# A change to a kernel

A Trainium2 kernel in raw Bass for eight cores. Each change is traced through the code before it is run; then its result is given, and at the end why.

## The inputs

From the reference program:

~~~python
D_MODEL = 1024
BATCH = 8
SEQ = 4096
DEPTH = 1
N_META = 16
BLOCK = 128
WINDOW = 128
HEAD_DIM = 64
A_HEADS = D_MODEL // 256
A_V_DIM = 2 * HEAD_DIM
A_WIDTH = A_HEADS * A_V_DIM
B_HEADS = D_MODEL // 128
B_KV_HEADS = max(1, B_HEADS // 4)
B_GROUP = B_HEADS // B_KV_HEADS
B_WIDTH = B_HEADS * HEAD_DIM
D_FF = -(-8 * D_MODEL // (3 * 256)) * 256
EPS = 1e-6
QA_W = A_HEADS * 2 * HEAD_DIM
KA_W = A_HEADS * 2 * HEAD_DIM
VA_W = A_WIDTH
QB_W = B_WIDTH
KB_W = B_KV_HEADS * HEAD_DIM
VB_W = B_KV_HEADS * HEAD_DIM
GATE_W = D_MODEL
PROJ_W = QA_W + KA_W + VA_W + QB_W + KB_W + VB_W + 2 * GATE_W
def setup_inputs(seed: int = 0) -> dict:
    key = jax.random.key(seed)
    ks = jax.random.split(key, 20)
    def w(k, shape, fan_in):
        return jax.random.normal(k, shape, jnp.float32) * (fan_in ** -0.5)
    def gain(k, shape):
        return 1.0 + 0.02 * jax.random.normal(k, shape, jnp.float32)
    return {
        "x": jax.random.normal(ks[0], (BATCH, SEQ, D_MODEL), jnp.float32),
        "meta_tokens": jax.random.normal(ks[1], (N_META, D_MODEL), jnp.float32),
        "norm_mix": gain(ks[2], (DEPTH, D_MODEL)),
        "w_in": w(ks[3], (DEPTH, D_MODEL, PROJ_W), D_MODEL),
        "lambda_q1": 0.1 * jax.random.normal(ks[4], (DEPTH, HEAD_DIM), jnp.float32),
        "lambda_k1": 0.1 * jax.random.normal(ks[5], (DEPTH, HEAD_DIM), jnp.float32),
        "lambda_q2": 0.1 * jax.random.normal(ks[6], (DEPTH, HEAD_DIM), jnp.float32),
        "lambda_k2": 0.1 * jax.random.normal(ks[7], (DEPTH, HEAD_DIM), jnp.float32),
        "subln_gain": gain(ks[8], (DEPTH, A_V_DIM)),
        "sink_logits": 0.5 * jax.random.normal(ks[9], (DEPTH, B_HEADS), jnp.float32),
        "w_branch_a": w(ks[10], (DEPTH, A_WIDTH, D_MODEL), A_WIDTH),
        "w_branch_b": w(ks[11], (DEPTH, B_WIDTH, D_MODEL), B_WIDTH),
        "w_out": w(ks[12], (DEPTH, D_MODEL, D_MODEL), D_MODEL),
        "norm_ffn": gain(ks[13], (DEPTH, D_MODEL)),
        "w_ff_gate": w(ks[14], (DEPTH, D_MODEL, D_FF), D_MODEL),
        "w_ff_up": w(ks[15], (DEPTH, D_MODEL, D_FF), D_MODEL),
        "w_ff_down": w(ks[16], (DEPTH, D_FF, D_MODEL), D_FF),
        "norm_final": gain(ks[17], (D_MODEL,)),
    }
~~~

## The kernel

This version passes the check below. Parts that the changes do not touch are left out, as marked.

~~~python
import numpy as np
import ml_dtypes
import concourse.bass as bass
import concourse.mybir as mybir
from concourse.bass_utils import run_bass_kernel_spmd
F32 = mybir.dt.float32
BF16 = mybir.dt.bfloat16
AF = mybir.ActivationFunctionType
ALU = mybir.AluOpType
AX = mybir.AxisListType
D = 1024
SEQ = 4096
NMETA = 16
L = SEQ + NMETA
DFF = 2816
PROJ_W = 4352
EPS = 1e-6
LAMBDA_INIT = 0.8 - 0.6 * 1.0
SLOPE_A = [2.0 ** (-2.0 * (i + 1)) for i in range(4)]
SLOPE_B = [2.0 ** (-1.0 * (i + 1)) for i in range(8)]
NEG = -8.0 * 30000.0 * 16.0
THR = 60.0
HEADS = (3, 2, 1, 0)
NW = 9
UNITS = 42
SBUF_LO, SBUF_HI = 16512, 229344
class Arena:
    def __init__(self, nc, base, limit):
        self.nc = nc
        self.off = base
        self.limit = limit
        self.n = 0
    def alloc(self, name, shape, dt):
        nbytes = int(np.prod(shape[1:])) * (2 if dt == BF16 else 4)
        o = (self.off + 63) // 64 * 64
        assert o + nbytes <= self.limit, (name, o, nbytes, self.limit)
        self.off = o + nbytes
        self.n += 1
        return self.nc.alloc_sbuf_tensor_at(f"{name}_{self.n}", list(shape), dt, offset=o)
def make_consts():
    kl = np.arange(128, dtype=np.float64)[:, None]
    cst = np.zeros((128, 288), np.float64)
    for h in range(4):
# ... lines 44 to 47 left out
        for qb in range(4):
            cst[:, 256 + h * 4 + qb] = np.exp(-s * (128.0 * qb + kl[:, 0]))
            cst[:, 272 + h * 4 + qb] = np.exp(-s * (511.0 - 128.0 * qb - kl[:, 0]))
    dist = np.abs(np.arange(896, dtype=np.float64)[None, :] - 384.0 - kl)
    bw = np.zeros((128, 3, 4, 128), np.float64)
    ql = np.arange(128, dtype=np.float64)[None, :]
    for r in range(4):
        s = 8.0 * SLOPE_B[r]
# ... lines 56 to 62 left out
def first_order():
    jobs, order = [], []
    def job(kind, t, i, on):
        jobs.append(dict(j=len(jobs), kind=kind, t=t, i=i, on=on))
        order.append(("job", jobs[-1]))
    for kb in range(5):
        order.append(("turn", kb))
    for t in range(8):
        for h in range(4):
            job("K", t, h, "v")
        if t < 7:
            order.append(("turn", 5 + 4 * t))
        job("KB", t, 0, "v")
        for i in range(4):
            job("V", t, i, "v")
            job("VB", t, i, "a")
            if i in (1, 3) and t < 7:
                order.append(("turn", 6 + 4 * t + i // 2))
        for h in range(4):
            job("Q", t, h, "a")
        if t < 7:
            order.append(("turn", 8 + 4 * t))
        for r in range(4):
            job("QB", t, r, "a")
# ... lines 87 to 93 left out
    for jb in jobs:
        count[jb["on"]] += 1
        jb["done"] = count[jb["on"]]
    return jobs, order, count
def attention_items():
    tiles = []
    n = grp = nbias = 0
    for T in range(8):
        items = []
        for hi, h in enumerate(HEADS):
            slope = SLOPE_A[h]
            below = [j for j in range(0, 4 * T) if slope * (128.0 * (4 * T - j - 1) + 1.0) < THR]
            above = [j for j in range(4 * T + 4, 32) if slope * (128.0 * (j - 4 * T - 4) + 1.0) < THR]
            groups = [("below", below), ("diag", [-1, 4 * T, 4 * T + 1, 4 * T + 2, 4 * T + 3]), ("above", above)]
            groups = [g for g in groups if g[1]]
            for gi, (gname, blocks) in enumerate(groups):
                for bi, blk in enumerate(blocks):
                    items.append(dict(br="A", n=n, T=T, h=h, kv=T * 4 + hi, gname=gname, blk=blk, first=(bi == 0),
                                      last=(bi == len(blocks) - 1), first_group=(gi == 0),
                                      last_group=(gi == len(groups) - 1), grp=grp, rows=16 if blk < 0 else 128,
                                      bias=(gname == "diag" and blk >= 0), nb=nbias,
                                      head_start=(gi == 0 and bi == 0), tile_start=(hi == 0 and gi == 0 and bi == 0)))
                    n += 1
                    nbias += 1 if items[-1]["bias"] else 0
                grp += 1
        for i in range(4 * T, 4 * T + 4):
            kinds = [(-1, -1)] + ([(0, i - 1)] if i > 0 else []) + [(1, i)] + ([(2, i + 1)] if i < 31 else [])
            for ti, (ty, j) in enumerate(kinds):
                items.append(dict(br="B", n=n, T=T, i=i, ty=ty, blk=j, first=(ti == 0), last=(ti == len(kinds) - 1),
                                  grp=grp, rows=16 if ty < 0 else 128, bias=(ty >= 0), nb=nbias, head_start=False,
                                  tile_start=False))
                n += 1
                nbias += 1 if ty >= 0 else 0
            grp += 1
        items[-1]["tile_end"] = True
        tiles.append(items)
    return tiles
def kv_range(T, h):
    slope = SLOPE_A[h]
    blocks = ([j for j in range(0, 4 * T) if slope * (128.0 * (4 * T - j - 1) + 1.0) < THR] + list(range(4 * T, 4 * T + 4))
              + [j for j in range(4 * T + 4, 32) if slope * (128.0 * (j - 4 * T - 4) + 1.0) < THR])
    return min(blocks), max(blocks) + 1
def gate_chunks():
    for t in range(8):
        for f in range(8):
            for br in range(2):
                for part in range(2):
                    yield 4, ("G", t, f, br, part)
def post_chunks(T):
    yield 12, ("gap",)
    for f in range(8):
        for br in range(2):
            yield 4, ("Y", T, f, br)
    yield 12, ("gap",)
    for blk in range(4):
        for half in range(2):
            yield 4, ("W", T, blk, half, 0)
            yield 4, ("W", T, blk, half, 1)
            if half == 0 and blk > 0:
                yield 0, ("rs", T, blk - 1)
        yield 0, ("sq", T, blk)
        if blk >= 2:
            yield 3, ("tr", T, blk - 2)
    yield 8, ("gap",)
    yield 0, ("rs", T, 3)
    yield 3, ("tr", T, 2)
    yield 10, ("gap",)
    yield 3, ("tr", T, 3)
    yield 8, ("gap",)
    for f in range(22):
        for sel in range(2):
            for part in range(2):
                yield 4, ("gu", T, f, sel, part)
    for half in range(2):
        for blk in range(4):
            for k in range(6):
                yield 4 if k < 5 else 2, ("dn", T, half, blk, k)
                if half == 1 and blk > 0 and k == 0:
                    yield 0, ("fsq", T, blk - 1)
                if half == 1 and blk > 0 and k == 3:
                    yield 0, ("fo", T, blk - 1)
    yield 0, ("fsq", T, 3)
    yield 0, ("fo", T, 3)
def ring_job(step):
    k = step[0]
    if k == "G":
        return step[:4], step[4] == 0, step[4] == 1
    if k == "W":
        return step[:4], step[4] == 0, step[4] == 1
    if k == "gu":
        return step[:4], step[4] == 0, step[4] == 1
    if k == "dn":
        return step[:4], step[4] == 0, step[4] == 5
    if k in ("Y", "tr", "yt", "bt"):
        return step, True, True
    return None, False, False
def second_order(tiles):
    steps = []
    waiting = []
    prev = None
    for T in range(9):
        items = tiles[T] if T < 8 else []
        chunks = list(gate_chunks()) if T == 0 else list(post_chunks(T - 1))
        weight = [1.0 + (1.2 if it["bias"] else 0.0) + (0.6 if it["last"] else 0.0) for it in items]
        total = sum(c for c, _ in chunks)
        tail = 6 if T == 0 else 2
        head = sum(weight[:len(weight) - tail]) if items else 1.0
        done, upto, pos = 0.0, 0.0, 0
        def put(step):
            k = step[0]
            if waiting and (k not in ("gu", "dn", "W", "G") or (k == "gu" and step[3] == 0 and step[4] == 0)
                            or (k == "dn" and step[4] == 0) or (k in ("W", "G") and step[4] == 0 and step[3] == 0)
                            or waiting[0][0] == "fin"):
                steps.append(waiting.pop(0))
            if k != "gap":
                steps.append(step)
        for ii, it in enumerate(items):
            steps.append(("s", it))
            if prev is not None:
                steps.append(("v", prev))
                if prev["br"] == "A" and prev["last"] and prev["last_group"]:
                    waiting += [("fin", prev["T"], prev["h"], k) for k in range(5)] + [("yt", prev["T"], prev["h"])]
                elif prev["br"] == "B" and prev["last"]:
                    waiting.append(("bt", prev["T"], prev["i"]))
            prev = it
            upto += weight[ii]
            goal = total * min(1.0, upto / head)
            before = pos
            while pos < len(chunks) and done + chunks[pos][0] / 2 <= goal:
                if chunks[pos][1][0] == "Y" and chunks[pos][1][2:] == (0, 0):
                    steps.extend(waiting)
                    waiting.clear()
                put(chunks[pos][1])
                done += chunks[pos][0]
                pos += 1
            if pos == before and waiting:
                steps.append(waiting.pop(0))
        if T == 8 or not items:
            if prev is not None:
                steps.append(("v", prev))
                waiting.append(("bt", prev["T"], prev["i"]))
                prev = None
            steps.extend(waiting)
            waiting.clear()
        while pos < len(chunks):
            put(chunks[pos][1])
            pos += 1
        if T == 0:
            steps.append(("gates_done",))
    return steps
def ring_tables(steps):
    jobs = {}
    for st in steps:
        name, first, last = ring_job(st)
        if name is not None and first:
            jobs[name] = dict(j=len(jobs))
    na = nv = 0
    for st in steps:
        name, first, last = ring_job(st)
        if name is None or not last:
            continue
        if name[0] == "G":
            na += 1
            jobs[name]["free"] = ("a", na)
        elif name[0] == "gu" and name[3] == 0:
            continue
        elif name[0] == "gu":
            jobs[("gu", name[1], name[2], 0)]["free"] = ("v", nv + 1)
            jobs[name]["free"] = ("v", nv + 2)
            nv += 2
        else:
            nv += 1
            jobs[name]["free"] = ("v", nv)
    by_number = {jb["j"]: jb for jb in jobs.values()}
    return jobs, by_number
def build_nc():
    nc = bass.Bass("TRN2", target_bir_lowering=False)
    def din(name, shape, dt=F32):
        return nc.dram_tensor(name, list(shape), dt, kind="ExternalInput").ap()
    x = din("x", [SEQ, D])
    meta = din("meta_tokens", [NMETA, D])
    w_in = din("w_in", [D, PROJ_W])
    w_ba = din("w_branch_a", [512, D])
    w_bb = din("w_branch_b", [512, D])
    w_out = din("w_out", [D, D])
    w_g = din("w_ff_gate", [D, DFF])
    w_u = din("w_ff_up", [D, DFF])
    w_d = din("w_ff_down", [DFF, D])
    n_mix = din("norm_mix", [D])
    n_ffn = din("norm_ffn", [D])
    n_fin = din("norm_final", [D])
    lam_in = [din(n, [64]) for n in ("lambda_q1", "lambda_k1", "lambda_q2", "lambda_k2")]
    subln_d = din("subln_gain", [128])
    sink_d = din("sink_logits", [8])
    cst_d = din("cst", [128, 288])
    wt_d = din("wtab", [128, 896])
    bwt_d = din("bwtab", [128, 1536])
    ident_d = din("ident", [128, 128], BF16)
    out = nc.dram_tensor("out", [SEQ, D], F32, kind="ExternalOutput").ap()
    w_scr = nc.dram_tensor("w_scr", [UNITS, 128, 2048], BF16, kind="Internal").ap()
    k_scr = nc.dram_tensor("k_scr", [4, 128, 4096], BF16, kind="Internal").ap()
    v_scr = nc.dram_tensor("v_scr", [4, 128, 32, 129], BF16, kind="Internal").ap()
    qa_scr = nc.dram_tensor("qa_scr", [8, 128, 4, 512], BF16, kind="Internal").ap()
    qb_scr = nc.dram_tensor("qb_scr", [8, 128, 4, 512], BF16, kind="Internal").ap()
    g_scr = nc.dram_tensor("g_scr", [64, 128, 2, 512], F32, kind="Internal").ap()
    PSF = nc.alloc_psum_tensor("psf", [128, 8 * 512], F32)
    PS3 = PSF.ap().rearrange("p (b n) -> p b n", n=512)
    def bank(i):
        return PS3[:, i, :]
    def bankb(i):
        return PSF.ap()[:, i * 512:(i + 1) * 512].bitcast(BF16)
    A = Arena(nc, SBUF_LO, SBUF_HI)
    ident = A.alloc("ident", [128, 128], BF16)
    cst = A.alloc("cst", [128, 288], F32)
    gmix = A.alloc("gmix", [128, 8], F32)
    gffn = A.alloc("gffn", [128, 8], F32)
    gfin = A.alloc("gfin", [128, D], F32)
    subln = A.alloc("subln", [128, 128], F32)
    esink = A.alloc("esink", [128, 8], F32)
    lams = A.alloc("lams", [128, 8], F32)
    stt = A.alloc("stt", [128, 8, 4], F32)
    mhalf = A.alloc("mhalf", [128, 4], F32)
    junk = A.alloc("junk", [128, D], BF16)
    KTb = A.alloc("KTb", [128, L], BF16)
    Vb = A.alloc("Vb", [128, 33, 2, 65], BF16)
    Kmeta = A.alloc("Kmeta", [128, 4, 16], BF16)
    Vmeta = A.alloc("Vmeta", [128, 4, 129], BF16)
    area_a = A.off
    KV_K = [A.alloc("kvk", [128, 4096], BF16) for _ in range(2)]
    KV_V = [A.alloc("kvv", [128, 32, 129], BF16) for _ in range(2)]
# ... lines 324 to 354 left out
    G = Arena(nc, area_g, SBUF_HI)
    G.n = 200
# ... lines 357 to 359 left out
    B = Arena(nc, area_g, SBUF_HI)
    B.n = 300
# ... lines 362 to 370 left out
    QT = [QT0, QT1]
    QTb = [QTb0, QTb1]
    neglam = lams[:, 4:5]
    def sem(name):
        return nc.alloc_semaphore(name)
    d_const, v_lam, a_lam, v_chain, p_ones = sem("d_const"), sem("v_lam"), sem("a_lam"), sem("v_chain"), sem("p_ones")
    d_xt = [sem(f"d_xt{i}") for i in range(3)]
    a_sq, p_rs, v_xs, t_tr, v_zh = sem("a_sq"), sem("p_rs"), sem("v_xs"), sem("t_tr"), sem("v_zh")
# ... lines 379 to 391 left out
    jobs1, order1, count1 = first_order()
    NJ1 = len(jobs1)
    tiles = attention_items()
    steps = second_order(tiles)
    ring, ring_no = ring_tables(steps)
    NCONST = 11
    GLAST = ring["G", 7, 7, 1]["j"]
    tr_of = {}
    def block_cols(kb):
        return (16, 0) if kb == 0 else (128, 16 + 128 * (kb - 1))
    def oreg(s, qb):
        ri = qb * 2 + s
        return 2 + ri // 3, (ri % 3) * 129, ri
    def rbank(name):
        return 5 + ring[name]["j"] % 3
    def freed(name):
        return ring[name]["free"][1]
    def unit(T, kind, *a):
        if kind == "Y":
            f, br = a
            return T * UNITS + (f // 4) * 2 + br
        if kind == "W":
            half, part = a
            return T * UNITS + 4 + half * 2 + part
        if kind == "gu":
            return T * UNITS + 8 + a[0]
        half, k = a
        return T * UNITS + 30 + half * 6 + k
    def units_done(st):
        if st[0] == "Y" and st[2] in (3, 7):
            return [unit(st[1], "Y", st[2], st[3])]
        if st[0] == "W" and st[2] == 3 and st[4] == 1:
            return [unit(st[1], "W", st[3], 0), unit(st[1], "W", st[3], 1)]
        if st[0] == "gu" and st[3] == 1 and st[4] == 1:
            return [unit(st[1], "gu", st[2])]
        if st[0] == "dn" and st[3] == 3:
            return [unit(st[1], "dn", st[2], st[4])]
        return []
    def program_tensor(pe):
        pe.wait_ge(d_const, 16 * NCONST)
        seen = set()
        for what, arg in order1:
# ... lines 434 to 447 left out
            if kind == "K" and i == 0:
                pe.wait_ge(v_zh, 5 + 4 * t)
            if t == 0 and kind not in seen:
                seen.add(kind)
                if kind == "K":
# ... lines 453 to 461 left out
            if jb["j"] >= 6:
                back = jobs1[jb["j"] - 6]
                if back["on"] == "a":
                    pe.wait_ge(a_first, back["done"])
                else:
                    pe.wait_ge(v_first, back["done"])
            c0 = 16 + 512 * t
            for c in range(8):
# ... lines 470 to 503 left out
        def claim(name):
            j = ring[name]["j"]
            if j >= 3:
                on, count = ring_no[j - 3]["free"]
                if on == "a":
                    pe.wait_ge(a_free, count)
                else:
                    pe.wait_ge(v_free, count)
        def weights(u):
            pe.wait_ge(d_w[u % NW], 16 * (u // NW + 1))
            return Wr[u % NW]
        for st in steps:
            k = st[0]
            if k == "s":
# ... lines 518 to 523 left out
                if n > 0:
                    pe.wait_ge(a_p, n)
                if it["br"] == "A":
                    kt = Kmeta[:, it["h"], :] if blk < 0 else KV_K[it["kv"] % 2][:, blk * 128:(blk + 1) * 128]
                    for s in range(2):
# ... lines 529 to 538 left out
            elif k == "v":
# ... lines 540 to 542 left out
                if it["first"] and it["grp"] > 0:
                    pe.wait_ge(v_g, it["grp"])
                if it["br"] == "A":
                    va = Vmeta[:rows, it["h"], :] if blk < 0 else KV_V[it["kv"] % 2][:, blk, :]
                    for qb in range(4):
                        for s in range(2):
                            ob, oo, ri = oreg(s, qb)
                            ins = pe.matmul(PS3[:, ob, oo:oo + 129], lhsT=Pt[n % 2][:rows, s, qb * 128:(qb + 1) * 128],
                                            rhs=va, start=(it["first"] and ri % 3 == 0), stop=it["last"],
                                            skip_group_check=True)
                else:
                    for g in range(2):
                        for r in range(4):
                            ins = pe.matmul(PS3[:, 2 + g, r * 65:(r + 1) * 65],
                                            lhsT=Pt[n % 2][:rows, g, r * 128:(r + 1) * 128], rhs=Vb[:rows, blk + 1, g, :],
                                            start=(it["first"] and r == 0), stop=it["last"], skip_group_check=True)
                ins.then_inc(t_pv, 1)
            elif k == "yt":
                T, h = st[1:]
                claim(st)
# ... lines 563 to 566 left out
                ins.then_inc(t_job, 1)
            elif k == "bt":
                T, i = st[1:]
                claim(st)
# ... lines 571 to 575 left out
            elif k == "G":
                t, f, br, part = st[1:]
                name = st[:4]
                if part == 0:
                    claim(name)
                for c in range(4 * part, 4 * part + 4):
                    ins = pe.matmul(bank(rbank(name)), lhsT=Wg[:, c, br * 1024 + f * 128:br * 1024 + (f + 1) * 128],
                                    rhs=Zhn[:, c, 16 + 512 * t:16 + 512 * (t + 1)], start=(c == 0), stop=(c == 7))
                if part == 1:
                    ins.then_inc(t_job, 1)
            elif k == "Y":
                T, f, br = st[1:]
                claim(st)
                w = weights(unit(T, "Y", f, br))
                if f == 0 and br == 0:
                    pe.wait_ge(v_free, max([freed(("yt", T, h)) for h in HEADS] +
                                           [freed(("bt", T, i)) for i in range(4 * T, 4 * T + 4)]))
                for c in range(4):
                    ins = pe.matmul(bank(rbank(st)), lhsT=w[:, c * 512 + (f % 4) * 128:c * 512 + (f % 4 + 1) * 128],
                                    rhs=yT[:, br * 4 + c, :], start=(c == 0), stop=(c == 3))
                ins.then_inc(t_job, 1)
            elif k == "W":
# ... lines 598 to 609 left out
            elif k == "tr":
# ... lines 611 to 616 left out
                ins.then_inc(t_job, 1)
            elif k == "gu":
                T, f, sel, part = st[1:]
                name = st[:4]
                if part == 0:
                    claim(name)
                if f == 0 and sel == 0 and part == 0:
                    pe.wait_ge(v_free, freed(("tr", T, 3)))
                w = weights(unit(T, "gu", f))
                for c in range(4 * part, 4 * part + 4):
                    ins = pe.matmul(bank(rbank(name)), lhsT=w[:, c * 256 + sel * 128:c * 256 + (sel + 1) * 128],
                                    rhs=mT[:, c, :], start=(c == 0), stop=(c == 7))
                if part == 1:
                    ins.then_inc(t_job, 1)
            elif k == "dn":
                T, half, blk, kk = st[1:]
                name = st[:4]
# ... lines 634 to 636 left out
                if half == 0 and blk == 0:
                    pe.wait_ge(v_free, freed(("gu", T, 4 * kk + nf - 1, 1)))
                w = weights(unit(T, "dn", half, kk))
                for c in range(nf):
                    f = 4 * kk + c
# ... lines 642 to 647 left out
    def program_scalar(act):
# ... lines 649 to 652 left out
        def square_in(kb):
            rows, col0 = block_cols(kb)
            act.wait_ge(d_xt[kb % 3], 16 * (kb // 3 + 1))
            if kb > 0:
                act.wait_ge(a_sq, kb)
            act.activation(out=junk[:rows, :], in_=xt[kb % 3][:rows, :], func=AF.Square, scale=1.0 / 32.0,
                           accum_out=stt[:rows, kb % 3, 0:1]).then_inc(a_sq, 1)
        square_in(0)
        square_in(1)
        for what, arg in order1:
# ... lines 663 to 684 left out
            else:
                act.activation(out=KTb[:, 0:16], in_=bank(b)[:, 0:16], func=AF.Copy).then_inc(a_first, 1)
        for st in steps:
            k = st[0]
            if k == "s":
                it = st[1]
                n, rows, T, blk = it["n"], it["rows"], it["T"], it["blk"]
                if n >= 2:
                    act.wait_ge(t_pv, n - 1)
                if it["bias"]:
                    act.wait_ge(v_b, it["nb"] + 1)
                else:
                    act.wait_ge(t_s, n + 1)
                if it["br"] == "A" and it["gname"] != "diag":
                    h = it["h"]
                    col = h * 32 + (4 * T - blk) if it["gname"] == "below" else 128 + h * 32 + (blk - 4 * T - 4)
                    act.activation(out=Pt[n % 2][:, :, :], in_=PS3[:, 0:2, :], func=AF.Exp, scale=0.125,
                                   bias=cst[:, col:col + 1]).then_inc(a_p, 1)
                else:
                    act.activation(out=Pt[n % 2][:rows, :, :], in_=PS3[:rows, 0:2, :], func=AF.Exp,
                                   scale=0.125).then_inc(a_p, 1)
            elif k == "G" and st[4] == 1:
                t, f, br, part = st[1:]
                q = t * 8 + f
                act.wait_ge(t_job, ring[st[:4]]["j"] + 1)
                if q >= 2 and br == 0:
                    act.wait_ge(d_gst[q % 2], 16 * (q // 2))
                act.activation(out=gst[q % 2][:, br, :], in_=bank(rbank(st[:4])), func=AF.Tanh, scale=0.5).then_inc(a_free, 1)
            elif k == "sq":
                T, blk = st[1:]
# ... lines 715 to 721 left out
                act.activation(out=junk[:, :], in_=h1[:, blk, :], func=AF.Square, scale=1.0 / 32.0,
                               accum_out=stt[:, blk, 0:1]).then_inc(a_sq2, 1)
            elif k == "gu" and st[3] == 0 and st[4] == 1:
                T, f = st[1:3]
                act.wait_ge(t_job, ring[st[:4]]["j"] + 1)
                if T * 22 + f >= 2:
                    pT, pf = divmod(T * 22 + f - 2, 22)
                    act.wait_ge(v_free, freed(("gu", pT, pf, 1)))
                act.activation(out=tg[f % 2][:, :], in_=bank(rbank(st[:4])), func=AF.Tanh, scale=0.5).then_inc(a_tg, 1)
            elif k == "fsq":
                T, blk = st[1:]
                o = T * 4 + blk
                act.wait_ge(v_free, freed(("dn", T, 1, blk)))
                act.wait_ge(a_sq2, 4 * T + 4)
                if o > 0:
# ... lines 737 to 739 left out
    def program_vector(ve):
        nch = [0]
        def chain(ins):
            ins.then_inc(v_chain, 1)
            nch[0] += 1
        ve.wait_ge(d_const, 16 * NCONST)
        chain(ve.tensor_scalar(out=subln[:], in0=subln[:], scalar1=(1.0 - LAMBDA_INIT) * 128.0 ** 0.5, scalar2=None,
                               op0=ALU.mult))
        for i in range(2):
            chain(ve.tensor_tensor(out=lamj[:, i, :], in0=lamt[:, 2 * i, :], in1=lamt[:, 2 * i + 1, :], op=ALU.mult))
        for i in range(2):
            ve.wait_ge(v_chain, 2 + i)
            ve.tensor_reduce(out=lams[:, i:i + 1], in_=lamj[:, i, :], axis=AX.X, op=ALU.add).then_inc(v_lam, 1)
        ve.wait_ge(a_lam, 2)
        chain(ve.tensor_tensor(out=lams[:, 5:6], in0=lams[:, 3:4], in1=lams[:, 2:3], op=ALU.subtract))
        ve.wait_ge(v_chain, nch[0])
        chain(ve.tensor_scalar(out=lams[:, 4:5], in0=lams[:, 5:6], scalar1=-LAMBDA_INIT, scalar2=None, op0=ALU.add))
        def norm_in(kb):
            rows, col0 = block_cols(kb)
            ve.wait_ge(p_rs, kb + 1)
            if kb >= 2:
                ve.wait_ge(t_tr, kb - 1)
            ve.tensor_scalar(out=xs[kb % 2][:rows, :], in0=xt[kb % 3][:rows, :], scalar1=stt[:rows, 4 + kb % 3, 0:1],
                             scalar2=None, op0=ALU.mult).then_inc(v_xs, 1)
        norm_in(0)
        ve.wait_ge(p_ones, 3)
        for what, arg in order1:
            if what == "turn":
                kb = arg
                if kb + 1 < 33:
                    norm_in(kb + 1)
                rows, col0 = block_cols(kb)
                pv = bankb(6 + kb % 2).rearrange("p (c t) -> p c t", t=128)
                ve.wait_ge(t_tr, kb + 1)
                ve.tensor_tensor(out=Zhn[:, :, col0:col0 + rows], in0=pv[:, :, 0:rows],
                                 in1=gmix[:, :].unsqueeze(2).broadcast_to([128, 8, rows]), op=ALU.mult).then_inc(v_zh, 1)
                continue
            jb = arg
            if jb["on"] != "v":
                continue
            kind, t, i, b = jb["kind"], jb["t"], jb["i"], jb["j"] % 6
            ve.wait_ge(t_first, jb["j"] + 1)
            if kind == "K":
                if i == 0 and t > 0:
                    ve.wait_ge(d_kst, 16 * t)
                ve.tensor_copy(out=kst[:, i, :], in_=bank(b)).then_inc(v_first, 1)
            elif kind == "KB":
                ve.tensor_copy(out=KTb[:, 16 + 512 * t:16 + 512 * (t + 1)], in_=bank(b)).then_inc(v_first, 1)
            elif kind == "V":
                if i == 0 and t > 0:
                    ve.wait_ge(d_vst, 16 * t)
                ve.tensor_copy(out=vst[:, :, i, 0:128], in_=bank(b).rearrange("p (h n) -> p h n", n=128)).then_inc(v_first, 1)
            elif kind == "Vm":
                ve.tensor_copy(out=Vmeta[:16, :, 0:128],
                               in_=bank(b)[:16, :].rearrange("p (h n) -> p h n", n=128)).then_inc(v_first, 1)
            else:
                ve.tensor_copy(out=Vb[:16, 0, :, 0:64],
                               in_=bank(b)[:16, 0:128].rearrange("p (g d) -> p g d", d=64)).then_inc(v_first, 1)
        ve.wait_ge(d_tab, 32)
        flat = acc[:].rearrange("p r c -> p (r c)")
        accv = acc[:].rearrange("p (q s) c -> p q s c", s=2)
        for st in steps:
            k = st[0]
            if k == "s" and st[1]["bias"]:
                it = st[1]
                ve.wait_ge(t_s, it["n"] + 1)
                for s in range(2):
                    if it["br"] == "A":
                        off = 384 - 128 * (it["blk"] - 4 * it["T"])
                        ins = ve.scalar_tensor_tensor(out=PS3[:, s, :], in0=wtab[:, off:off + 512],
                                                      scalar=-8.0 * SLOPE_A[it["h"]], in1=PS3[:, s, :],
                                                      op0=ALU.mult, op1=ALU.add)
                    else:
                        ins = ve.scalar_tensor_tensor(out=PS3[:, s, :], in0=bwt[:, it["ty"], :],
                                                      scalar=(1.0, 1.0 / 16.0)[s], in1=PS3[:, s, :],
                                                      op0=ALU.mult, op1=ALU.add)
                ins.then_inc(v_b, 1)
            elif k == "v" and st[1]["last"] and st[1]["br"] == "A":
                it = st[1]
                gname, h = it["gname"], it["h"]
                ve.wait_ge(t_pv, it["n"] + 1)
                if it["grp"] > 0:
                    ve.wait_ge(v_g, it["grp"])
                for qb in range(4):
                    ob0, oo0, ri0 = oreg(0, qb)
                    ob1, oo1, ri1 = oreg(1, qb)
                    pieces = [(ob0, oo0, ri0, 258)] if ob0 == ob1 else [(ob0, oo0, ri0, 129), (ob1, oo1, ri1, 129)]
                    base = 256 if gname == "below" else 272
                    cap = cst[:, base + h * 4 + qb:base + h * 4 + qb + 1]
                    for ob, oo, ri, w in pieces:
                        src = PS3[:, ob, oo:oo + w]
                        dst = flat[:, ri * 129:ri * 129 + w]
                        if it["first_group"] and gname == "diag":
                            ins = ve.tensor_copy(out=dst, in_=src)
                        elif it["first_group"]:
                            ins = ve.tensor_scalar(out=dst, in0=src, scalar1=cap, scalar2=None, op0=ALU.mult)
                        elif gname == "diag":
                            ins = ve.tensor_tensor(out=dst, in0=src, in1=dst, op=ALU.add)
                        else:
                            ins = ve.scalar_tensor_tensor(out=dst, in0=src, scalar=cap, in1=dst, op0=ALU.mult, op1=ALU.add)
                ins.then_inc(v_g, 1)
            elif k == "v" and st[1]["last"]:
                it = st[1]
                i = it["i"]
                ve.wait_ge(t_pv, it["n"] + 1)
                for g in range(2):
                    ins = ve.tensor_copy(out=osb[:, g, :], in_=PS3[:, 2 + g, 0:260])
                ins.then_inc(v_g, 1)
                ve.wait_ge(v_g, it["grp"] + 1)
                ov = osb[:, :, :].rearrange("p g (r e) -> p (g r) e", e=65)
                chain(ve.tensor_tensor(out=d8[:, 0, :], in0=ov[:, :, 64], in1=esink[:, :], op=ALU.add))
                ve.wait_ge(v_chain, nch[0])
                chain(ve.reciprocal(out=d8[:, 1, :], in_=d8[:, 0, :]))
                ve.wait_ge(v_chain, nch[0])
                if i >= 2:
                    ve.wait_ge(t_job, ring["bt", (i - 2) // 4, i - 2]["j"] + 1)
                ve.tensor_tensor(out=ybb[i % 2][:, :].rearrange("p (r d) -> p r d", d=64), in0=ov[:, :, 0:64],
                                 in1=d8[:, 1, :].unsqueeze(2).broadcast_to([128, 8, 64]), op=ALU.mult).then_inc(v_yb, 1)
            elif k == "fin":
                T, h, kk = st[1:]
                hn = T * 4 + HEADS.index(h)
                if kk == 0:
                    grp = [it["grp"] for it in tiles[T] if it["br"] == "A" and it["h"] == h and it["last_group"]][-1]
                    ve.wait_ge(v_g, grp + 1)
                    chain(ve.reciprocal(out=rr8[:, :, :], in_=accv[:, :, :, 128]))
                    ve.wait_ge(v_chain, nch[0])
                    chain(ve.tensor_scalar(out=rn4[:, :], in0=rr8[:, :, 1], scalar1=neglam, scalar2=None, op0=ALU.mult))
                elif kk == 1:
                    ve.wait_ge(v_chain, nch[0])
                    chain(ve.tensor_tensor(out=yv4[:, :, :], in0=accv[:, :, 0, 0:128],
                                           in1=rr8[:, :, 0].unsqueeze(2).broadcast_to([128, 4, 128]), op=ALU.mult))
                    chain(ve.tensor_tensor(out=t4[:, :, :], in0=accv[:, :, 1, 0:128],
                                           in1=rn4[:, :].unsqueeze(2).broadcast_to([128, 4, 128]), op=ALU.mult))
                elif kk == 2:
                    ve.wait_ge(v_chain, nch[0])
                    chain(ve.tensor_tensor(out=yv4[:, :, :], in0=yv4[:, :, :], in1=t4[:, :, :], op=ALU.add))
                    ve.wait_ge(v_chain, nch[0])
                    chain(ve.tensor_tensor(out=t4[:, :, :], in0=yv4[:, :, :], in1=yv4[:, :, :], op=ALU.mult))
                elif kk == 3:
                    ve.wait_ge(v_chain, nch[0])
                    ve.tensor_reduce(out=ss4[:, 0, :], in_=t4[:, :, :], axis=AX.X, op=ALU.add).then_inc(v_ss, 1)
                else:
                    ve.wait_ge(p_ss, hn + 1)
                    chain(ve.tensor_tensor(out=yv4[:, :, :], in0=yv4[:, :, :],
                                           in1=ss4[:, 1, :].unsqueeze(2).broadcast_to([128, 4, 128]), op=ALU.mult))
                    ve.wait_ge(v_chain, nch[0])
                    if hn > 0:
                        ve.wait_ge(t_job, ring["yt", (hn - 1) // 4, HEADS[(hn - 1) % 4]]["j"] + 1)
                    ve.tensor_tensor(out=ybf4[:, :, :], in0=yv4[:, :, :],
                                     in1=subln[:, :].unsqueeze(1).broadcast_to([128, 4, 128]), op=ALU.mult).then_inc(v_y, 1)
            elif k == "yt":
                T, h = st[1:]
                ve.wait_ge(t_job, ring[st]["j"] + 1)
                if T > 0:
                    ve.wait_ge(t_job, ring["Y", T - 1, 7, 1]["j"] + 1)
                ve.tensor_copy(out=yT[:, h, :], in_=bankb(rbank(st))[:, 0:512]).then_inc(v_free, 1)
            elif k == "bt":
                T, i = st[1:]
                ve.wait_ge(t_job, ring[st]["j"] + 1)
                ve.tensor_copy(out=yT[:, 4:8, (i % 4) * 128:(i % 4 + 1) * 128],
                               in_=bankb(rbank(st))[:, 0:512].rearrange("p (c t) -> p c t", t=128)).then_inc(v_free, 1)
            elif k == "Y":
                T, f, br = st[1:]
                q = T * 8 + f
                ve.wait_ge(t_job, ring[st]["j"] + 1)
                if br == 0:
                    ve.wait_ge(d_sg[q % 2], 16 * (q // 2 + 1))
                ve.scalar_tensor_tensor(out=sgG[q % 2][:, br, :], in0=sgG[q % 2][:, br, :], scalar=1.0, in1=bank(rbank(st)),
                                        op0=ALU.add, op1=ALU.mult).then_inc(v_free, 1)
            elif k == "W" and st[4] == 1:
# ... lines 910 to 914 left out
            elif k == "rs":
# ... lines 916 to 918 left out
                if m >= 2:
                    ve.wait_ge(t_job, ring["tr", (m - 2) // 4, (m - 2) % 4]["j"] + 1)
                ve.tensor_scalar(out=hsb[blk % 2][:, :], in0=h1[:, blk, :], scalar1=stt[:, blk, 2:3], scalar2=None,
                                 op0=ALU.mult).then_inc(v_hs, 1)
            elif k == "tr":
# ... lines 924 to 926 left out
                ve.tensor_tensor(out=mT[:, :, blk * 128:(blk + 1) * 128], in0=pv[:, :, :],
                                 in1=gffn[:, :].unsqueeze(2).broadcast_to([128, 8, 128]), op=ALU.mult).then_inc(v_free, 1)
            elif k == "gu" and st[3] == 1 and st[4] == 1:
                T, f = st[1:3]
                gate, up = ("gu", T, f, 0), ("gu", T, f, 1)
                ve.wait_ge(a_tg, T * 22 + f + 1)
                ve.scalar_tensor_tensor(out=tg[f % 2][:, :], in0=tg[f % 2][:, :], scalar=1.0, in1=bank(rbank(gate)),
# ... lines 934 to 936 left out
                ve.tensor_tensor(out=hidT[:, f, :], in0=tg[f % 2][:, :], in1=bank(rbank(up)), op=ALU.mult).then_inc(v_free, 1)
            elif k == "dn" and st[4] == 5:
                T, half, blk = st[1:4]
                ve.wait_ge(t_job, ring[st[:4]]["j"] + 1)
# ... lines 941 to 947 left out
    def program_gpsimd(po):
        nch = [0]
        def root(dst, src, eps):
            po.tensor_scalar(out=src, in0=src, scalar1=eps, scalar2=None, op0=ALU.add).then_inc(p_chain, 1)
            nch[0] += 1
            po.wait_ge(p_chain, nch[0])
            return po.tensor_tensor(out=dst, in0=src, in1=mhalf[:src.shape[0], 0:src.shape[1]], op=ALU.pow)
        po.memset(mhalf[:], -0.5).then_inc(p_half, 1)
# ... lines 956 to 967 left out
        def load_wg(j):
            po.dma_start(out=Wg[:, :, j * 512:(j + 1) * 512],
                         in_=w_in[:, 2304 + j * 512:2304 + (j + 1) * 512].rearrange("(c p) n -> p c n", p=128)).then_inc(d_wg, 16)
# ... lines 971 to 1003 left out
        def load_q(T):
            po.dma_start(out=QT[T % 2][:], in_=qa_scr[T]).then_inc(d_q[T % 2], 16)
            po.dma_start(out=QTb[T % 2][:], in_=qb_scr[T]).then_inc(d_q[T % 2], 16)
        def load_kv(kv):
            T, h = kv // 4, HEADS[kv % 4]
            b0, b1 = kv_range(T, h)
            po.dma_start(out=KV_K[kv % 2][:, b0 * 128:b1 * 128], in_=k_scr[h][:, b0 * 128:b1 * 128]).then_inc(d_kv[kv % 2], 16)
            po.dma_start(out=KV_V[kv % 2][:, b0:b1, :], in_=v_scr[h][:, b0:b1, :]).then_inc(d_kv[kv % 2], 16)
# ... lines 1012 to 1021 left out
        load_kv(1)
        for st in steps:
            k = st[0]
            if k == "v":
                it = st[1]
                if it["br"] == "A" and it["last"] and it["last_group"] and it["kv"] + 2 < 32:
                    po.wait_ge(t_pv, it["n"] + 1)
                    load_kv(it["kv"] + 2)
                if it["br"] == "B" and it["last"] and it["i"] % 4 == 3 and 2 <= it["T"] + 2 < 8:
                    po.wait_ge(t_pv, it["n"] + 1)
                    load_q(it["T"] + 2)
            elif k == "gates_done":
# ... lines 1034 to 1037 left out
                load_q(1)
            elif k == "fin" and st[3] == 3:
                hn = st[1] * 4 + HEADS.index(st[2])
                po.wait_ge(v_ss, hn + 1)
# ... lines 1042 to 1055 left out
    def program_sync(sp):
# ... lines 1057 to 1067 left out
        def load_block(kb):
            if kb >= 3:
                sp.wait_ge(v_xs, kb - 2)
            sp.dma_start(out=xt[kb % 3][:, :], in_=x[(kb - 1) * 128:kb * 128, :]).then_inc(d_xt[kb % 3], 16)
        load_block(2)
        for what, arg in order1:
# ... lines 1074 to 1079 left out
            if kind == "K" and i == 3:
                sp.wait_ge(v_first, jb["done"])
                sp.dma_start(out=k_scr[:, :, 512 * t:512 * (t + 1)].rearrange("h p n -> p h n"), in_=kst[:]).then_inc(d_kst, 16)
            elif kind == "V" and i == 3:
                sp.wait_ge(v_first, jb["done"])
                sp.dma_start(out=v_scr[:, :, 4 * t:4 * t + 4, :].rearrange("h p k n -> p h k n"), in_=vst[:]).then_inc(d_vst, 16)
            elif kind == "Q" and i == 3:
                sp.wait_ge(a_first, jb["done"])
                sp.dma_start(out=qa_scr[t], in_=qst[0][:]).then_inc(d_qst[0], 16)
            elif kind == "QB" and i == 3:
                sp.wait_ge(a_first, jb["done"])
                sp.dma_start(out=qb_scr[t], in_=qst[1][:]).then_inc(d_qst[1], 16)
        sp.wait_ge(t_first, NJ1)
# ... lines 1093 to 1101 left out
        def load_unit(u):
            w = u % UNITS
            n = 1024 if w in (35, 41) else 2048
            sp.dma_start(out=Wr[u % NW][:, 0:n], in_=w_scr[w][:, 0:n]).then_inc(d_w[u % NW], 16)
        def load_gates(q):
            sp.dma_start(out=sgG[q % 2][:], in_=g_scr[q]).then_inc(d_sg[q % 2], 16)
        def load_x(T, blk):
            m = T * 4 + blk
            sp.dma_start(out=h1[:, blk, :], in_=x[128 * m:128 * (m + 1), :]).then_inc(d_x[blk], 16)
        nu = 0
        for st in steps:
            k = st[0]
            if k == "G" and st[3] == 1 and st[4] == 1:
# ... lines 1115 to 1143 left out
            for u in units_done(st):
                if u + NW < 8 * UNITS:
                    if st[0] == "dn" and st[4] < 5:
                        nu += 1
                        sp.wait_ge(t_u, nu)
# ... lines 1149 to 1160 left out
def kernel(x, meta_tokens, norm_mix, w_in, lambda_q1, lambda_k1, lambda_q2, lambda_k2, subln_gain, sink_logits,
# ... lines 1162 to 1176 left out
    in_maps = [dict(shared, x=xx[b]) for b in range(ncores)]
    res = run_bass_kernel_spmd(nc, in_maps, core_ids=list(range(ncores)))
    return np.stack([np.asarray(r["out"], dtype=np.float32) for r in res.results], axis=0)
~~~

## The check

Each version is built for the chip and then run in the instruction-level simulator with its race detector on. The run must end, and the outputs must be finite and agree with the reference within bounds. A version can fail by a data race, a semaphore race, a deadlock, NaN or inf, wrong values, a read of memory that it has not written, or a refusal by the build. The simulator fills memory that was never written with NaN and refuses most reads of bytes that still belong to an earlier tile.

## Change 1, to the kernel above

~~~diff
--- before.py
+++ after.py
@@ -194,11 +194,7 @@
     for T in range(9):
         items = tiles[T] if T < 8 else []
         chunks = list(gate_chunks()) if T == 0 else list(post_chunks(T - 1))
-        weight = [1.0 + (1.2 if it["bias"] else 0.0) + (0.6 if it["last"] else 0.0) for it in items]
-        total = sum(c for c, _ in chunks)
-        tail = 6 if T == 0 else 2
-        head = sum(weight[:len(weight) - tail]) if items else 1.0
-        done, upto, pos = 0.0, 0.0, 0
+        pos = 0
         def put(step):
             k = step[0]
             if waiting and (k not in ("gu", "dn", "W", "G") or (k == "gu" and step[3] == 0 and step[4] == 0)
@@ -207,7 +203,7 @@
                 steps.append(waiting.pop(0))
             if k != "gap":
                 steps.append(step)
-        for ii, it in enumerate(items):
+        for it in items:
             steps.append(("s", it))
             if prev is not None:
                 steps.append(("v", prev))
@@ -216,17 +212,7 @@
                 elif prev["br"] == "B" and prev["last"]:
                     waiting.append(("bt", prev["T"], prev["i"]))
             prev = it
-            upto += weight[ii]
-            goal = total * min(1.0, upto / head)
-            before = pos
-            while pos < len(chunks) and done + chunks[pos][0] / 2 <= goal:
-                if chunks[pos][1][0] == "Y" and chunks[pos][1][2:] == (0, 0):
-                    steps.extend(waiting)
-                    waiting.clear()
-                put(chunks[pos][1])
-                done += chunks[pos][0]
-                pos += 1
-            if pos == before and waiting:
+            if waiting:
                 steps.append(waiting.pop(0))
         if T == 8 or not items:
             if prev is not None:
~~~

### Trace

1. The hunks, in order.
 - Hunk 1 drops `weight`, `total`, `tail`, `head`, `done` and `upto`. Only `pos = 0` stays. These are host-side numbers that pace the step list.
 - Hunk 2 turns `for ii, it in enumerate(items)` into `for it in items`.
 - Hunk 3 removes the pacing `while` inside the item loop, and with it the `steps.extend(waiting)` before the first `Y` of a tile. Each item now pops at most one entry of `waiting`. All chunks of a tile go through the trailing `while pos < len(chunks)` after the items.
 - No instruction, shape or allocation changes. The order of `steps` changes, and so do the ring numbers `j` (banks 5 to 7) and the counts behind `t_job` and `v_free`.

2. Names. `ii`, `weight`, `goal`, `done` and `before` are not used in the remaining printed lines of `second_order`. `put` uses `waiting` and `steps` only. The host code runs to its end.

3. New order for tile 0. The items of tile 0 are emitted with `s` and `v`, then the 256 gate halves, then `gates_done`. Does tile 0 itself stall? The `yt` steps of tile 0 sit among the items, but the extra wait in the vector's `yt` branch is under `if T > 0`. The gate jobs are freed by `a_free` from the scalar's Tanh, and the claims look back three jobs already issued. The parts of the sync loop that store gates are left out; the scalar's printed wait `d_gst[q % 2] >= 16 * (q // 2)` follows the same job order as before. No blocked wait shows in tile 0.

4. Does `acc` get overwritten early now that one entry is popped per item? The closest case is head 0 at T = 1. With slope 1/4, `below` has two blocks, because 0.25 * 129 = 32.25 is under 60 and 0.25 * 257 = 64.25 is not.
 - After the previous head ends, the iteration of the first item pops `fin 0` and the second pops `fin 1`.
 - The third iteration emits the `v` that evacuates the new group into `acc`.
 - `fin 1` is the last reader of `accv`, and it stands one step earlier on the same vector queue. The reads into `rr8`, `yv4` and `t4` precede the write. The order of the list holds, and this place closes.

5. Tile 1: where do `Y` of tile 0 and `yt` of tile 1 land? With T = 1 in `second_order`, `chunks` is `post_chunks(0)`, which yields `("Y", 0, f, br)`. These now come only after all items of tile 1. Head 3 of tile 1 ends early in those items, and then `waiting += [("fin", ...) for k in range(5)] + [("yt", prev["T"], prev["h"])]` queues six entries. One is popped per item, so `yt(1, 3)` is emitted at the sixth iteration after head 3, during head 2. Every `Y(0, ...)` stands far behind it. Before the change, the paced loop spread the chunks among the items, and `Y(0, ...)`, the first of them, came early.

6. Does anything wait on that order? The vector's branch says:
 `if T > 0: ve.wait_ge(t_job, ring["Y", T - 1, 7, 1]["j"] + 1)`.
 For `yt(1, 3)` the vector waits until the tensor engine has finished ring job `Y(0, 7, 1)`. The wait is real: it protects `yT` of tile 0, which the `Y(0)` matmuls still have to read. `t_job` rises by one per ring job in ring order, so the value cannot be reached before the tensor queue gets to `Y(0, 7, 1)`.

7. Can the tensor engine get there without the vector? Head 2 at T = 1 has slope 1/64. Its `below` holds blocks 0 to 3, since (128 * 3 + 1) / 64 is about 6. Its first items are therefore four `below`, then diagonal block -1 without bias, then blocks 4, 5, 6 and 7 with bias.
 - Call them items 0 to 8. Iterations 0 to 5 pop `fin 0` to `fin 4` and `yt(1, 3)`.
 - Iteration 5 emits `s(item 5)`, `v(item 4)`, `yt(1, 3)`. The vector does the bias for item 5 and stops in `yt(1, 3)`.
 - Iteration 6 emits `s(item 6)`, which has bias. The vector never reaches its `scalar_tensor_tensor`, so `v_b` does not rise for it.
 - The scalar's `act.wait_ge(v_b, it["nb"] + 1)` for item 6 holds for ever, so `a_p` misses that increment.
 - The tensor engine's `if n > 0: pe.wait_ge(a_p, n)` at `s(item 7)` needs the exponential of item 6. It never passes.

8. Is there another way out? The tensor queue must pass `s(item 7)` before `Y(0, 0, 0)`, since each engine's program follows `steps` in order. The pull-ahead the Trainium skill describes for TensorE moves LDWEIGHTS only; matmuls stay in program order, and a blocked wait is not bypassed. `t_job` is raised by the tensor engine only in the printed lines. The cycle is: vector waits for tensor's `Y(0, 7, 1)`, tensor waits for scalar's `a_p`, scalar waits for vector's `v_b`. It contains no DMA and no timing, so it is the same on every schedule.

9. Does the trailing `while`, without a flush before the first `Y`, matter as well? `Y(T, 0, 0)` makes the tensor engine wait for `freed(("bt", T, i))`. `bt(0, 3)` is queued at the first item of tile 1 and popped there, ahead of `Y(0)`. For T - 1 = 7 the branch `if T == 8 or not items` extends the list first. The removed flush is harmless.

10. Could a race or bad read be met earlier? Up to `yt(1, 3)` the printed waits of the `s`, `v`, `fin`, `bt` and `G` steps are unchanged and keyed to counts computed from the new list. Loads at `gates_done` are partly left out and cannot be judged, but their place after the last gate stays.

11. Weighing. The riskiest place is `yt(1, 3)` ahead of `Y(0, 7, 1)`, and no line closes it. The three-engine cycle is certain. The forecast is a deadlock in tile 1, soon after the gates are done, before any output is stored.

Verdict before the run: it deadlocks (chance of passing: 2 in 100).

### Result

The version deadlocked.

~~~text
DeadlockException: Deadlock detected!
simulate(): machine quiescent with 5 timeline(s) still parked — deadlock:
  Core 0: PE waits for ACT, ACT waits for DVE, DVE waits for PE.
  Core 0: PE is stuck at I-4946 (EventSemaphore, just before kernel.py:515): a_p (Sem140) is 140 and must be >= 141. ACT I-22770 (Activation, kernel.py:690) would add 1, but comes 1 instruction after I-22769, where ACT is stuck; 725 more instructions would add to it.
  Core 0: ACT is stuck at I-22769 (EventSemaphore, just before kernel.py:690): v_b (Sem139) is 32 and must be >= 33. DVE I-26394 (TensorScalarPtr, kernel.py:795) would add 1, but comes 4 instructions after I-26390, where DVE is stuck; 189 more instructions would add to it.
  Core 0: DVE is stuck at I-26390 (EventSemaphore, just before kernel.py:881): t_job (Sem145) is 137 and must be >= 159. PE I-5339 (Matmult, kernel.py:551) would add 1, but comes 393 instructions after I-4946, where PE is stuck; 694 more instructions would add to it.
  Core 0: SP is stuck at I-31296 (EventSemaphore, just before kernel.py:1093): p_m (Sem170) is 0 and must be >= 1. PL I-30438 (TensorTensor, kernel.py:1041) would add 1, but comes 22 instructions after I-30416, where PL is stuck; 63 more instructions would add to it.
  Core 0: PL is stuck at I-30416 (EventSemaphore, just before kernel.py:996): t_pv (Sem141) is 140 and must be >= 167. PE I-4957 (Matmult, kernel.py:536) would add 1, but comes 11 instructions after I-4946, where PE is stuck; 725 more instructions would add to it.
~~~

## Trying a fix

Steps 5 to 8 found it. DVE's t_job >= 159 is `yt` waiting for `Y(0, 7, 1)`, stuck at 137; ACT's v_b >= 33 and PE's a_p >= 141 complete the cycle. The repair must place every `Y` of the previous tile before the new tile's `yt`.

~~~diff
--- before.py
+++ after.py
@@ -213,5 +213,11 @@
                     waiting.append(("bt", prev["T"], prev["i"]))
             prev = it
-            if waiting:
+            if T > 0 and it["tile_start"]:
+                steps.extend(waiting)
+                waiting.clear()
+                while chunks[pos][1][0] in ("gap", "Y"):
+                    put(chunks[pos][1])
+                    pos += 1
+            elif waiting:
                 steps.append(waiting.pop(0))
         if T == 8 or not items:
~~~

At the first item of each later tile the last `bt` is queued and flushed, then all sixteen `Y` steps follow, so `yt` and `bt` of the new tile stand behind the last reader of `yT`. The relative order of chunks and the pacing-free loop stay. Ring numbers and counts are recomputed from the list. The remaining risk is a left-out wait, or a reuse that depended on the old interleaving of items with the later chunks. Chance of passing: 88 in 100.

The patched version failed with a data race.

~~~text
RaceCondition: Single-core race (core 0)
WRITE(acc_27_69) without proper synchronization with prior op READ(acc_27_69) which is DVE instruction #413, but this WRITE is only synchronized with DVE instructions through #412.
Prior Instruction I-26514 : DVE TensorTensor out=[dt.float32@yv4_28_70_set:[[512, 128], [1, 512]]] in=[dt.float32@acc_27_69_set:[[1032, 128], [258, 4], [1, 128]], dt.float32@rr8_31_73_set:[[8, 128], [2, 4], [0, 128]]] op=AluOpType.mult  update:S[v_chain]++1
Current Instruction I-26518 : DVE TensorScalarPtr out=[dt.float32@acc_27_69_set:[[1032, 128], [1, 258]]] in=[dt.float32@psf_set+1024:[[4096, 128], [1, 258]], dt.float32@cst_2_44_set+256:[[288, 128], [1, 1]]] op0=AluOpType.mult reverse0=False op1=AluOpType.bypass reverse1=False apply_transpose=False is_tensor_scalar_addr=False is_scalar_tensor_tensor=False is_tensor_tensor_scan=False negate_second_output=False 
~~~

### A second try, on top of the first

The run shows the first fault gone: the deadlock does not return, and a fault it hid now shows. I-26514 is the `yv4` product of `fin 1`, DVE #413, reading `acc`; I-26518 scales the new head's `below` group from PSUM into `acc`, synchronized only through #412. Step 4 counted on queue order, which does not make the read finish first. A two-block `below` of head 0 ends at item 1, so its `v` comes in the third iteration, after `fin 1` but before `fin 2`, whose `v_chain` wait could have ordered it. The one-pop-per-item loop leaves it there. The evacuation's wait on `v_g` covers only an earlier group. The repair must wait for both `acc` reads of `fin 1`. A `v_chain` wait before every first group's write supplies that in any interleaving; later groups follow through `v_g`.

~~~diff
--- before.py
+++ after.py
@@ -813,4 +813,6 @@
                 if it["grp"] > 0:
                     ve.wait_ge(v_g, it["grp"])
+                if it["first_group"]:
+                    ve.wait_ge(v_chain, nch[0])
                 for qb in range(4):
                     ob0, oo0, ri0 = oreg(0, qb)
~~~

At that point `nch[0]` counts both products of `fin 1`, so the write to `acc` follows both reads. Every counted increment comes from an earlier vector instruction, so the wait cannot deadlock. `osb` stays guarded: each `bt` precedes the next B evacuation on the tensor queue, and that evacuation waits for `t_pv`. What remains is another reuse, in left-out lines, that relied on the old interleaving. Chance of passing: 85 in 100.

The patched version passed the check.

The pass confirms both patches together. The first alone met the race, the second was not run without the first, and the patched version was not run on a chip. They cure both faults. The first gives up part of the change: the sixteen `Y` steps leave the trailing loop and stand at the tile's start, ahead of where `yt` needs them. The second try's "in any interleaving" is false: the `v_chain` wait orders the reads only if `fin 1` stands earlier in `steps`. Its argument for `osb` also needs the tensor engine to wait on `v_yb` in `bt`, and the lines that would hold this wait are left out.

## Why change 1 failed

Each engine runs `steps` in order, so a wait must not need an entry behind it that the other engine can reach only after the waiting engine has gone on. The vector's `yt` wait for `Y` of the previous tile breaks this rule when that `Y` stands behind it with items in between that need the vector. The paced loop had put those `Y` steps early enough.

The second rule: an earlier place on the vector queue does not make a read finish before a later write, so a wait or an explicit drain must cover the read. Before the change, `put` also popped a `fin` with each chunk among the items. That could bring `fin 2`, which opens with a `v_chain` wait, ahead of the next write to `acc`. With one pop per item, a first group of two blocks is written before `fin 2`.

A chip would hang on the first fault too: these are real semaphore waits on in-order queues.

The trace in hindsight. The forecast of a deadlock was right, and by the real cause; steps 5 to 7 decided it.

Step 4 closes too early, on "The order of the list holds": that is queue order only. Neither `t_pv` nor the `v_g` of the previous group covers the end of the reads of `accv`. The first try's run reported the race that step 4 had ruled out. The failing version has the same order at T = 1, head 0, but stops in head 2 of that tile, before it gets there. Steps 3 and 10 set left-out lines aside; the runs met no fault in them.

To carry over. When a change moves whole groups of steps in a list that several in-order engines share, check each cross-tile wait, here `yt(T)` on `Y(T - 1, 7, 1)`, to see that the step it needs still comes earlier in the list, or can be reached without the engine that waits. Check also each buffer reused on one engine, here `acc`, for a wait or an explicit drain before its next write that covers its last read.
